# A change to a kernel

A Trainium2 kernel in raw Bass. Each change is traced through the code before it is run; then its result is given, and at the end why.

## The inputs

From the reference program:

~~~python
D_MODEL = 1024
BATCH = 1
SEQ = 512
DEPTH = 1
N_MIXERS = 2
N_META = 16
FOX_HEADS = 16
FOX_HEAD_DIM = D_MODEL // FOX_HEADS
FOX_Q_BLOCK = 128
HGRN_EXPAND = 128
HGRN_HEADS = D_MODEL // HGRN_EXPAND
HGRN_DK = HGRN_EXPAND
HGRN_DV = D_MODEL // HGRN_HEADS
HGRN_CHUNK = 64
FFN_HIDDEN = -(-8 * D_MODEL // (3 * 256)) * 256
N_FOX = (DEPTH + N_MIXERS - 1) // N_MIXERS
N_HGRN = DEPTH // N_MIXERS
EPS = 1e-6
CHUNK = 64
D_CONV = D_MODEL
CONV_K = 31
SSM_EXPAND = 2
D_INNER = SSM_EXPAND * D_MODEL
SSM_HEADDIM = 64
SSM_HEADS = D_INNER // SSM_HEADDIM
SSM_GROUPS = 4
SSM_HPG = SSM_HEADS // SSM_GROUPS
SSM_STATE = 128
SSM_CONV_K = 4
N_BRANCHES = 2
IN_GLU = 2 * D_CONV
IN_Z = D_INNER
IN_XBC = D_INNER + 2 * SSM_GROUPS * SSM_STATE
IN_DT = SSM_HEADS
IN_GATE = N_BRANCHES * D_MODEL
D_IN_PROJ = IN_GLU + IN_Z + IN_XBC + IN_DT + IN_GATE
MOE_GROUPS = 8
MOE_EXPERTS_PER_GROUP = 8
N_EXPERTS = MOE_GROUPS * MOE_EXPERTS_PER_GROUP
MOE_TOP_K = 2
D_FF_EXPERT = D_MODEL // 2
def setup_inputs(seed=0):
    out = dict(first_inputs(seed))
    for name, value in second_inputs(seed + 1).items():
        if name != "x":
            out[name + "_2"] = value
    return out
def setup_inputs(seed=0):
    import zlib
    import numpy as np
    out = dict(_drawn_inputs(seed))
    spreads = {}
    factors = {'attn_norm': 6.557,
     'ffn_norm': 3.544,
     'fox_q_norm': 8.0,
     'fox_k_norm': 8.0,
     'b_ada_2': 2.958,
     'norm1_g_2': 7.913,
     'cv_dw_b_2': 8.0,
     'cv_ln_g_2': 8.0,
     'cv_ln_b_2': 8.0,
     'ssm_conv_b_2': 8.0,
     'd_skip_2': 168.803,
     'ssm_norm_g_2': 8.0,
     'norm2_g_2': 6.317,
     'b_grp_2': 8.0,
     'b_er_2': 8.0,
     'final_g_2': 23.86}
    for name, (base, spread) in spreads.items():
        noise = np.random.default_rng([zlib.crc32(name.encode()), seed]).standard_normal(out[name].shape)
        drawn = base * np.exp(spread * noise) if base else spread * noise
        out[name] = jnp.asarray(drawn.astype(out[name].dtype))
    for name, factor in factors.items():
        out[name] = (out[name] * factor).astype(out[name].dtype)
    return out
~~~

## The kernel

This version passes the check below. Parts that the changes do not touch are left out, as marked.

~~~python
from collections import namedtuple
from contextlib import ExitStack
import numpy as np
import concourse.bass as bass
from concourse import mybir
F32 = mybir.dt.float32
U32 = mybir.dt.uint32
I32 = mybir.dt.int32
F32R = mybir.dt.float32r
ALU = mybir.AluOpType
ACT = mybir.ActivationFunctionType
AX = mybir.AxisListType.X
T = 512
NM = 16
L = T + NM
# ... lines 16 to 23 left out
CONST_COLS = [("ident", 128), ("ones", 128), ("bones", 128), ("ustrict", 128), ("cmask", 128), ("smask", 128),
# ... lines 25 to 41 left out
DMA_SEMS = ["const", "in0", "in1", "in2", "in3", "param", "ol", "c_d", "nck0", "nck1", "w0", "w1", "w2", "w3", "m0", "m1", "m2", "m3", "m4",
            "spill", "sgs0", "sgs1", "yspill", "ysp0", "ysp1", "y01", "ymix", "sgb", "x2b", "rw", "n2d0", "n2d1", "scat",
            "xg0", "xg1", "yo0", "yo1", "g2", "g2b", "acs_d", "ab0", "ab1", "ab2", "out"]
SEMS = ["sq", "sq_used", "dg", "lo_p", "lo_d", "hn", "hnm", "hn_hi", "sc", "gr_hi", "gr_lo", "gr_used",
        "nsq", "nrm", "lp_d", "lp_a", "cscan", "nckm", "qk", "sdone", "pmax", "pexp", "prec", "pnorm", "pv", "o_hi", "o_lo",
# ... lines 47 to 55 left out
class Banks:
    def __init__(self, ps, full, free):
        self.ps, self.full, self.free = ps, full, free
        self.turn, self.count, self.uses = 0, [0] * 8, {}
    def take(self, *key, bank=None, skip=()):
        if bank is None:
            while self.turn % 8 in skip:
                self.turn += 1
            bank = self.turn % 8
            self.turn += 1
# ... lines 66 to 73 left out
    def wait_ge(self, sem, value):
        if self.seen.get(id(sem), 0) < value:
            self.seen[id(sem)] = value
            self.engine.wait_ge(sem, value)
class Count:
    def __init__(self, sem):
        self.sem, self.n = sem, 0
    def next(self):
        self.n += 1
        return self.sem
# ... lines 84 to 109 left out
def bank_table(ps):
# ... lines 111 to 131 left out
    for c in range(2):
# ... lines 133 to 136 left out
        for kk in range(4):
            norm("v", 4 * c + kk, held)
# ... lines 139 to 146 left out
    ps.before = list(ps.count)
# ... lines 148 to 153 left out
    ps.turn = 0
# ... lines 155 to 423 left out
def build_program(nc, a):
    with ExitStack() as ctx:
        sem = {n: ctx.enter_context(nc.semaphore(n)) for n in DMA_SEMS + SEMS}
# ... lines 427 to 435 left out
        A = ctx.enter_context(nc.sbuf_tensor("arena", [128, 32768], F32))
# ... lines 437 to 440 left out
        CBM = ctx.enter_context(nc.sbuf_tensor("cbm", [128, 512], F32))
        ST = ctx.enter_context(nc.sbuf_tensor("stat", [128, 16], F32))
        PS = ctx.enter_context(nc.psum_tensor("ps", [128, 8, 512], F32))
        RR = parts["ring_r"]
        PSF = PS[:, :, :].rearrange("p a b -> p (a b)")
        ps = Banks(PS, full, free)
        bank_table(ps)
        def C(name, r0=0, r1=128):
            at, n = CO[name]
            return CS[r0:r1, at:at + n]
        def P(name, r0=0, r1=128):
            at, n = PO[name]
            return PR[r0:r1, at:at + n]
        def pc(name, k):
            at, _ = PO[name]
            return PR[:, at + k:at + k + 1]
        def view(off, *dims):
            v = A[:, off:off + int(np.prod(dims))]
            if len(dims) == 2:
                v = v.rearrange("p (a b) -> p a b", a=dims[0])
            return v
        def parts_at(off, n):
            return parts[f"r{off}"][:, :].rearrange("p (a b) -> p a b", a=n)
        def cols(x, a_):
            return x.rearrange("p (a b) -> p a b", a=a_)
        ident, ones, bones = C("ident"), C("ones"), C("bones")
        wf = cols(P("wf"), 8)
        loads, grans, GH, GL, ada_load, ssd_load = weight_table(a, RG, RR, wf, cols(P("wdt"), 8), sem)
        gran_done = granule_uses(ps, sem["gr_used"])
        assert len(gran_done) == len(grans)
        last_gran = {ld: t for t, (ld, _) in enumerate(grans)}
        TMP = [SCR[:, 0:528], SCR[:, 528:1056]]
        RST = SCR[:, 1056:1584]
        ACC = [RST, CBM[:, 0:512]]
        MEAN = CBM[:, :]
        SC = SCR[:, 1584:1592]
        MOD = SCR[:, 1592:1640]
        ADAP = view(30080, 1, 512)[:, 0, :]
        hT = view(0, 8, L)
        hnH, hnL = parts_at(4224, 8), parts_at(25984, 8)
        hnm = cols(CBM[:, 0:256], 8)
        kT, v = view(8448, 8, L), view(13696, 4, D)
        vm = view(31184, 1, D)[0:NM, 0, :]
        qT, gT = view(17792, 8, T), view(21888, 8, T)
        oH, oL = parts_at(8448, 8)[:, :, 0:T], parts_at(17792, 8)
        FL = view(30656, 4, L)[0:16]
        cT = FL[:, 0, :]
        NCK = [view(25984 + 1824 * i, 2, 912) for i in range(2)]
        NCK0 = cols(RG[:, WC:WC + 1824], 2)
        PB = [[SCR[:, 0:528], SCR[:, 528:1056]], [SCR[:, 1056:1584], A[:, 4224:4752]], [A[:, 4752:5280], A[:, 5280:5808]]]
        PT = [view(12672, 2, 512), view(5808, 2, 512)]
        PTM = [view(6832 + 256 * i, 2, 128)[0:NM] for i in range(2)]
        NMX, SUM = CBM[:, 256:320], CBM[:, 320:384]
        fH, fL = parts_at(4224, 8), parts_at(28672, 8)
        RB = A[:, 8320:8832]
        hidH, hidL = parts_at(12416, 12), parts_at(18560, 12)
        AD, ADS = [A[:, 26752 + 512 * i:27264 + 512 * i] for i in range(2)], A[:, 27776:28288]
        HTM = [A[:, 24704 + 512 * i:25216 + 512 * i] for i in range(4)]
        TF = HTM[2:4]
        x2 = view(28672, 8, T)
        n1H, n1L = parts_at(0, 8), parts_at(4096, 8)
        UW = T + 30
        u_rows, cv = view(8192, 8, UW), view(12528, 8, T)
        cvH, cvL = parts_at(8192, 8), parts_at(12528, 8)
        ymix = view(28672, 8, T)
        Bf, Cf, Bt = view(18432, 4, T), view(20480, 4, T), view(22528, 4, 512)
        RAW = [A[:, at:at + 515] for at in (24576, 25092, 16640)] + [SCR[:, 0:515]]
        DT = view(25632, 4, T)[0:32]
        dtT, acsT = DT[:, 0, :], DT[:, 2, :]
        ALOG = P("alog", 0, 32)
        TK = view(27680, 5, 128)
        SGS = [A[:, 17408 + 512 * i:17920 + 512 * i] for i in range(2)]
        xsf, xdt, yT = view(8192, 4, T), view(10240, 4, 512), view(28672, 8, T)
        STS = [A[:, 13312 + 512 * i:13824 + 512 * i] for i in range(3)]
        XD = [A[:, 14848 + 512 * i:15360 + 512 * i] for i in range(2)]
        EB = [A[:, at:at + 512] for at in (15872, 16384, 25632)]
        ZB = [A[:, 16896:17408], A[:, 26144:26656]]
        MB = [view(12288, 2, 512), view(17408, 2, 512), view(26656, 2, 512)]
        CB2 = cols(CBM[:, :], 1).broadcast_to([128, 2, 512])
        ymix2, x2b, y01, SG = view(24576, 8, T), view(0, 8, T), view(8192, 8, T), view(20480, 8, T)
        yH, yL = [parts_at(12288, 8), parts_at(4096, 8)], [parts_at(8192, 8), parts_at(28672, 8)]
        mH, mL = parts_at(16384, 8), parts_at(24576, 8)
        RW = view(8192, 8, 72)
        RWG, RBC = view(9584, 8, 72), A[:, 10608:10680]
        SH2, SC2 = P("mod2r")[:, 0:8], P("mod2r")[:, 8:16]
        LG = view(8768, 4, 72)
        gmax, gidx, emax, eidx, eg, el8 = (view(9088 + o, 4, 8) for o in (0, 32, 64, 96, 128, 200))
        s1, s2, gp, tmp1, tmp2 = (view(9248 + 4 * i, 4, 1) for i in (0, 1, 2, 5, 6))
        msel, OHS, POS = view(9328, 4, 64), view(10096, 4, 64), view(10352, 4, 64)
        OH = [view(9584 + 256 * i, 4, 64) for i in range(2)]
        PRE = cols(SCR[:, 1056:1376], 5)
# ... lines 532 to 545 left out
        h2t = view(4096, 4, D)
        n2t = [A[:, 1024 * tt:1024 * tt + 1024] for tt in range(4)]
        XG = [A[:, 1024 * i:1024 * (i + 1)] for i in range(2)]
        XT = [view(2048 + 1024 * i, 8, 128) for i in range(2)]
        H13 = [A[:, 8192 + 512 * i:8192 + 512 * (i + 1)] for i in range(2)]
        YO = [A[:, 9216 + 512 * i:9216 + 512 * (i + 1)] for i in range(2)]
        HT = [view(10240 + 256 * i, 4, 64) for i in range(2)]
        SL = [view(10752 + 256 * i, 4, 64) for i in range(2)]
        EW = [A[:, 12288 + WC * i:12288 + WC * (i + 1)] for i in range(3)]
        OXG, OXT = XG[0][0:BLK, :], view(2048, 8, BLK)
# ... lines 556 to 565 left out
        def per_head(row, c, g):
            at = c * 32 + 8 * g
            return TK[:, row, at:at + 8].rearrange("p (h d) -> p h d", d=1).broadcast_to([128, 8, 64])
        def pick(n, h, m):
            return C("ident", 0, n)[:, h:h + 1].broadcast_to([n, m])
# ... lines 571 to 637 left out
        def pe(e):
# ... lines 639 to 675 left out
            def filler(out, n):
                for _ in range(n):
                    e.matmul(out, ones[:, 0:64], CS[:, 0:256], start=True, stop=True)
# ... lines 679 to 685 left out
            def sums_by_token(name, off=0):
# ... lines 687 to 693 left out
                for tt in range(4):
                    at = slice(off + 128 * tt, off + 128 * tt + 128)
                    for x in both[0]:
                        m = e.matmul(u.ap[:, tt:tt + 1], x[:, at], ones[:, 0:1], start=x is both[0][0], stop=x is both[0][1])
                    if many == 2:
                        out = u.ap[:, 4 + tt:5 + tt]
                        for x in both[0]:
                            e.matmul(out, x[:, at], C("eps"), start=x is both[0][0], stop=False)
                        for x in both[1]:
                            m = e.matmul(out, x[:, at], ones[:, 0:1], start=False, stop=x is both[1][1])
                m.then_inc(u.full, 1)
                if name == "x":
                    u = ps("xq")
                    w.wait_ge(u.free, u.n)
                    for x in both[0]:
                        m = e.matmul(u.ap[0:NM, 0:1], x[:, 0:NM], ones[:, 0:1], start=x is both[0][0], stop=x is both[0][1])
                    m.then_inc(u.full, 1)
            def spread(name, *key):
# ... lines 712 to 714 left out
                e.matmul(u.ap, ones, RST[:, :T], start=True, stop=True).then_inc(u.full, 1)
            def ada_columns(n):
# ... lines 717 to 719 left out
                for j in range(4):
                    m = e.matmul(u.ap[:, j:j + 1], ADS[:, j * 128:(j + 1) * 128], ones[:, 0:1], start=True, stop=True)
# ... lines 722 to 747 left out
            e.matmul(u.ap[:, 0:NM], ones[0:NM, :], RST[0:NM, T:L], start=True, stop=True).then_inc(u.full, 1)
            fill(2, "k", 0)
            pair([ps("k", 0), ps("k", 1)], XN)
            for c in range(2):
# ... lines 752 to 758 left out
                for j in range(4):
                    m = e.matmul(u.ap[:, 16 * j:16 * j + 16], ADAP[:, j * 128:(j + 1) * 128], C("sel16"), start=True, stop=True)
# ... lines 761 to 768 left out
            for c in range(2):
                ld = grans[9 + 4 * c][0]
                meta(ps("vm", c), ld, RG[:, (ld % 2) * WC:(ld % 2 + 1) * WC].rearrange("p (k n) -> p k n", k=8))
                for kk in range(4):
                    _, wh, wl = granule()
                    for tt in range(4):
                        u = ps("v", c, tt)
                        sl = slice(tt * 128, (tt + 1) * 128)
                        if kk == 0:
                            w.wait_ge(u.free, u.n)
                        for k in range(2):
                            kx = 2 * kk + k
# ... lines 781 to 783 left out
                        if kk == 3:
# ... lines 785 to 787 left out
                    head_norm("v", 4 * c + kk)
# ... lines 789 to 791 left out
                e.matmul(u.ap[0:16], C("sel16"), ADAP, start=True, stop=True).then_inc(u.full, 1)
# ... lines 793 to 885 left out
            def conv_sum(k):
# ... lines 887 to 890 left out
                m = e.matmul(u.ap, ones, cv[:, k, :], start=k == 0, stop=k == 7)
# ... lines 892 to 894 left out
            for q in range(4):
# ... lines 896 to 899 left out
                if q == 1:
# ... lines 901 to 903 left out
                    for c in range(4):
                        m = e.transpose(u.ap[:, c * 32:c * 32 + 32], dtT[:, c * 128:(c + 1) * 128], C("ident", 0, 32)[:, 0:32])
# ... lines 906 to 922 left out
            for c in range(4):
                m = e.transpose(u.ap[0:32, c * 128:(c + 1) * 128], TK[:, 0, c * 32:(c + 1) * 32], ident)
# ... lines 925 to 938 left out
            for c in range(4):
                m = e.transpose(u.ap[:, c * 32:c * 32 + 32], acsT[:, c * 128:(c + 1) * 128], C("ident", 0, 32)[:, 0:32])
# ... lines 941 to 945 left out
            e.matmul(u.ap[:, 0:128], ident[:, 127:128].broadcast_to([128, 128]), TK[:, 1, :], start=True, stop=True).then_inc(u.full, 1)
# ... lines 947 to 1060 left out
            for nt in range(8):
                whole("mo", nt, X=XM)
                if nt == 0:
# ... lines 1064 to 1066 left out
                    for k in range(8):
                        m = e.matmul(u.ap[:, 0:72], modcol(3, k).broadcast_to([128, 128]), RW[:, k, :], start=k == 0, stop=k == 7)
# ... lines 1069 to 1085 left out
            e.matmul(u.ap[:, 0:256], C("ustrict"), OHS.rearrange("p a b -> p (a b)"), start=True, stop=False)
            e.matmul(u.ap[:, 0:256], ones, PRE[:, 0:4, :].rearrange("p a b -> p (a b)"), start=False, stop=True)
            e.matmul(u.ap[:, 256:320], ones, PRE[:, 4, :], start=True, stop=True).then_inc(u.full, 1)
# ... lines 1089 to 1126 left out
            def turn(ex):
# ... lines 1128 to 1144 left out
            for n in range(NE + 2):
# ... lines 1146 to 1150 left out
                if 1 <= n <= NE:
                    turn(n - 1)
# ... lines 1153 to 1156 left out
            def block(at, done):
                loop_wait(e, osem["gather"], done * 16)
                for k in range(8):
                    m = e.transpose(PS[:, 0, k * BLK:(k + 1) * BLK], OXG[:, k * 128:(k + 1) * 128], C("ident", 0, BLK)[:, 0:BLK])
# ... lines 1161 to 1191 left out
        def act(e):
# ... lines 1193 to 1221 left out
            def root(u, name, nk, early=True):
                if name != "x":
                    w.wait_ge(sem["dg"], diags[name] - 1)
                if early:
                    e.activation(ST[:, 12:13], C("eps"), ACT.Sqrt)
                return evict(ST[:, 0:4], u, ACT.Sqrt, src=u.ap[:, 0:4], scale=1.0 / nk, bias=C("eps"))
            def head_norm(stage, j):
                done, new = norm_at(stage, j)
                if done is not None:
                    w.wait_ge(sem["nrm"], done)
                    for seg, (s0, n) in enumerate(SEGL if done < 8 else SEGT):
                        u = ps("nm", done, seg)
                        evict(RST[:, s0:s0 + n], u, ACT.Sqrt, src=u.ap[:, :n], scale=1.0 / 64, bias=C("eps"))
                if new is not None:
                    if new < 8:
                        x, n, u = kT[:, new, :], L, ps("k", new)
# ... lines 1238 to 1253 left out
            e.activation(ST[:, 12:13], C("eps"), ACT.Sqrt)
            for k in range(8):
                w.wait_ge(sem[f"in{k // 2}"], 16)
                square_row("x", k, hT[:, k, :], L)
            split_to(0)
            root(ps("x"), "x", D, early=False)
            u = ps("xq")
            evict(ST[0:NM, 4:5], u, ACT.Sqrt, src=u.ap[0:NM, 0:1], scale=1.0 / D, bias=C("eps", 0, NM))
            split_to(1)
            for k in range(8):
                w.wait_ge(sem["hn"], k + 1)
                e.activation(hnH[:, k, :], TMP[k % 2][:, NM:L], ACT.Copy).then_inc(sem["hn_hi"], 1)
            w.wait_ge(sem["param"], 16)
            e.activation(SC, P("c"), ACT.Silu).then_inc(sem["sc"], 1)
            w.wait_ge(sem["hn"], 8)
            for c in range(2):
                split_to(4 * c + 3)
                if c:
                    to_adap(ps("km", c), ps("ks", c))
                for nt in range(4 * c, 4 * c + 4):
                    next_tile()
                    evict(kT[:, nt, NM:L], ps("k", nt), ACT.Copy)
                    head_norm("k", nt)
                    if nt == 1:
                        to_adap(ps("km", 0), ps("ks", 0))
            next_tile()
            u = ps("f", 0)
            evict(FL[:, 0, NM:L], u, ACT.Identity, src=u.ap[0:16], bias=P("bf", 0, 16))
            u = ps("f", 1)
            evict(FL[:, 0, 0:NM], u, ACT.Identity, src=u.ap[0:16, :NM], bias=P("bf", 0, 16))
            w.wait_ge(sem["lp_d"], 1)
            e.activation(FL[:, 1, :], FL[:, 1, :], ACT.Exp).then_inc(sem["lp_a"], 1)
            for c in range(2):
                split_to(used[0] + 3)
                to_adap(ps("vm", c), ps("vs", c))
                for kk in range(4):
                    next_tile()
                    if kk == 3:
                        for tt in range(4):
                            evict(v[:, tt, c * 512:(c + 1) * 512], ps("v", c, tt), ACT.Copy)
                    head_norm("v", 4 * c + kk)
            for nt in range(8):
                next_tile()
                evict(qT[:, nt, :], ps("q", nt), ACT.Copy)
                head_norm("q", nt)
            for nt in range(8):
                next_tile()
                evict(gT[:, nt, :], ps("g", nt), ACT.Sigmoid)
                if nt < 2:
                    head_norm("g", nt)
            for m in range(32 + 3):
                if 2 <= m < 34:
                    u = ps("t", m - 2)
                    at = 128 * ((m - 2) % 4 + 1)
                    if m >= 4:
                        w.wait_ge(*pv_done(m - 4))
                    w.wait_ge(u.full, u.n + 1)
                    evict(PT[m % 2][:, :, 0:at], u, ACT.Copy, src=PS[:, 4:6, 0:at])
                    u = ps("tm", m - 2)
                    evict(PTM[m % 2], u, ACT.Copy, src=cols(u.ap[0:NM, 0:256], 2))
                if m < 32:
                    ln = NM + 128 * (m % 4 + 1)
                    for hh in range(2):
                        pb, n = PB[m % 3][hh][:, :ln], 2 * m + hh
                        w.wait_ge(sem["pmax"], n + 1)
                        e.activation(pb, pb, ACT.Exp, bias=NMX[:, n:n + 1], accum_out=SUM[:, n:n + 1]).then_inc(sem["pexp"], 1)
                if m >= 3 and (m - 3) % 4 == 3:
                    i = (m - 3) // 4
                    u = ps("o", i)
                    w.wait_ge(u.free, u.n + 1)
                    e.activation(oH[:, i, :], gT[:, i, :], ACT.Copy).then_inc(sem["o_hi"], 1)
            def square_after(u, name, k, src):
                w.wait_ge(u.free, u.n + 1)
                square_row(name, k, src, T)
            def high_fn(k):
                w.wait_ge(sem["hn"], 8 + k + 1)
                e.activation(fH[:, k, :], TF[k % 2], ACT.Copy).then_inc(sem["hn_hi"], 1)
            for nt in range(8):
                next_tile()
                if nt >= 2:
                    square_after(ps("op", nt - 2), "fn", nt - 2, hT[:, nt - 2, NM:L])
                if nt >= 1:
                    high_fn(nt - 1)
            square_after(ps("op", 6), "fn", 6, hT[:, 6, NM:L])
            high_fn(7)
            square_after(ps("op", 7), "fn", 7, hT[:, 7, NM:L])
            split_to(used[0] + 3)
            root(ps("fn"), "fn", D)
            evict(RB, ps("fnb"), ACT.Copy)
            def squares_fin(k):
                square_after(ps("fo", 1, k), "fin", k, hT[:, k, NM:L])
                square_row("fin", k, hT[:, k, NM:L], T, 1, pc("final_norm", k))
            for half, (k0, nk) in enumerate(HALVES):
# ... lines 1347 to 1363 left out
            e.activation(ST[:, 12:13], C("eps"), ACT.Sqrt)
# ... lines 1365 to 1367 left out
            e.activation(ST[:, 4:8], u.ap[:, 4:8], ACT.Sqrt, scale=1.0 / D, bias=C("eps2"))
            evict(ST[:, 8:12], u, ACT.Sqrt, src=u.ap[:, 0:4], scale=1.0 / D, bias=C("eps"))
# ... lines 1370 to 1384 left out
            for q in range(4):
# ... lines 1386 to 1393 left out
                if q == 3:
                    w.wait_ge(sem["lp_d"], 2)
                    e.activation(TK[:, 1, :], TK[:, 1, :], ACT.Exp).then_inc(sem["lp_a"], 1)
# ... lines 1397 to 1438 left out
            evict(TK[:, 1, :], u, ACT.Copy, src=u.ap[:, 0:128])
# ... lines 1440 to 1445 left out
            evict(TK[:, 2, :], u, ACT.Copy, src=u.ap[:, 0:128])
            next_tile()
            w.wait_ge(sem["tk_d"], 1)
            e.activation(TK[:, 3, :], TK[:, 3, :], ACT.Exp).then_inc(sem["tk2"], 1)
            e.activation(TK[:, 4, :], TK[:, 2, :], ACT.Exp).then_inc(sem["tk2"], 1)
# ... lines 1451 to 1462 left out
            def pair_a(g, i):
# ... lines 1464 to 1466 left out
                for hh in range(2):
                    for c in range(4):
                        sl, at = slice(c * 128, (c + 1) * 128), c * 32 + 2 * p + hh
                        e.activation(m[:, hh, sl], m[:, hh, sl], ACT.Relu, bias=TK[:, 1, at:at + 1], scale=-1.0).then_inc(sem["mrel"], 1)
# ... lines 1471 to 1575 left out
            e.activation(ST[:, 12:13], C("eps"), ACT.Sqrt)
# ... lines 1577 to 1602 left out
            for n in range(NE + 1):
                if n == 2:
                    for i in range(2):
                        w.wait_ge(sem[f"n2d{i}"], 32)
                        at = 2 * D + 512 * i
                        e.dma_start(G2[64 * i:64 * i + 64, :], a["g2_d"][:, at:at + 512].broadcast_to([64, 512])).then_inc(sem["g2b"], 16)
                    e.dma_start(FG, a["final_g"].broadcast_to([128, D])).then_inc(sem["param"], 16)
# ... lines 1610 to 1623 left out
            e.activation(SS, C("tok"), ACT.Sqrt).then_inc(sem["fc_a"], 1)
# ... lines 1625 to 1628 left out
            for tt in range(4):
# ... lines 1630 to 1633 left out
                e.activation(SS[:, tt:tt + 1], SS[:, tt:tt + 1], ACT.Sqrt, scale=1.0 / D, bias=C("eps")).then_inc(sem["fc_a"], 1)
# ... lines 1635 to 1637 left out
        def dve(e):
            w = Once(e)
            d = Count(sem["dve_c"])
            def last():
                w.wait_ge(d.sem, d.n)
# ... lines 1643 to 1647 left out
            def diagonal(r):
                return e.tensor_tensor(cols(RST[:, :T], 4), cols(ident, 1).broadcast_to([128, 4, 128]),
                                       r.rearrange("p (a b) -> p a b", b=1).broadcast_to([128, 4, 128]), ALU.mult).then_inc(sem["dg"], 1)
# ... lines 1651 to 1656 left out
                return ub.ap
            def add_squares(name, k, n=T, i=0):
                rows0, adds0, nk = sums[name]
                many = n_sums.get(name, 1)
                w.wait_ge(sem["sq"], rows0 + many * k + i + 1)
                if k >= 2:
                    w.wait_ge(sem["sq_used"], adds0 + many * (k - 2) + i + 1)
                acc = ACC[i][:, :n]
                e.tensor_tensor(acc, acc, square_of(name, k, i)[:, :n], ALU.add).then_inc(sem["sq_used"], 1)
            def low(name, k, dst, src, hi, hi_sem, value):
                w.wait_ge(hi_sem, value)
                e.tensor_tensor(dst, src, hi.bitcast(F32), ALU.subtract).then_inc(lows[name, k][0], 1)
            def head_norm(stage, j):
                i = norm_at(stage, j)[0]
                if i is None:
                    return
                k = i < 8
                x, gain, n = (kT[:, i, :], pc("kg", 0), L) if k else (qT[:, i - 8, :], pc("qg", 0), T)
                root_inverse([ps("nm", i, seg) for seg in range(2 if k else 1)], n)
                w.wait_ge(sem["param"], 16)
                e.scalar_tensor_tensor(x, x, gain, RST[:, :n], ALU.mult, ALU.mult).then_inc(sem["nrm"], 1)
            def two_back():
                w.wait_ge(d.sem, d.n - 1)
            def ada(n):
                i, aw = ada_load[n]
                w.wait_ge(sem["sc"], 1)
                w.wait_ge(loads[i].slot, loads[i].value)
                for k in range(8):
                    acc = AD[k % 2]
                    if k < 2:
                        e.tensor_scalar(acc, aw[:, k, :], SC[:, k:k + 1], None, ALU.mult).then_inc(d.next(), 1)
                    else:
                        two_back()
                        e.scalar_tensor_tensor(acc, aw[:, k, :], SC[:, k:k + 1], acc, ALU.mult, ALU.add).then_inc(d.next(), 1)
                last()
                e.tensor_tensor(ADS, AD[0], AD[1], ALU.add).then_inc(sem["adv"], 1)
            def mod(n):
                u = ps("adb", n)
                w.wait_ge(u.full, u.n + 1)
                o = PO["bada"][0] + 4 * n
                e.tensor_tensor(MOD[:, 4 * n:4 * n + 4], u.ap[:, 0:4], PR[:, o:o + 4], ALU.add).then_inc(u.free, 1)
            def log1p_exp(z, u):
# ... lines 1699 to 1705 stand in the diff
                e.reciprocal(s, s).then_inc(d.next(), 1)
                last()
                e.tensor_tensor(u, u, s, ALU.mult).then_inc(d.next(), 1)
                last()
# ... lines 1710 to 1718 stand in the diff
                e.tensor_scalar(q, q, 2.0, None, ALU.mult).then_inc(d.next(), 1)
                last()
            e.memset(hnm[:, :, NM:32], 0.0).then_inc(d.next(), 1)
            for k in range(1, 7):
                add_squares("x", k, L)
            u, ub, um = ps("x"), ps("xb"), ps("xm")
            w.wait_ge(u.free, u.n + 1)
            e.reciprocal(ST[:, 0:4], ST[:, 0:4]).then_inc(d.next(), 1)
            w.wait_ge(ps("xq").free, ps("xq").n + 1)
            e.reciprocal(ST[0:NM, 4:5], ST[0:NM, 4:5]).then_inc(d.next(), 1)
            last()
            diagonal(ST[:, 0:4])
            e.tensor_scalar(RST[0:NM, T:L], C("ident", 0, NM)[:, 0:NM], ST[0:NM, 4:5], None, ALU.mult).then_inc(sem["dg"], 1)
            w.wait_ge(sem["param"], 16)
            w.wait_ge(ub.full, ub.n + 1)
            w.wait_ge(um.full, um.n + 1)
            def low_x(k):
                if k in on_dve["x"]:
                    low("x", k, hnL[:, k, :], TMP[k % 2][:, NM:L], hnH[:, k, :], sem["hn_hi"], k + 1)
            for k in range(8):
                if k >= 2:
                    w.wait_ge(*lows["x", k - 2])
                e.scalar_tensor_tensor(TMP[k % 2][:, NM:L], hT[:, k, NM:L], pc("attn_norm", k), ub.ap, ALU.mult, ALU.mult).then_inc(sem["hn"], 1)
                e.scalar_tensor_tensor(hnm[:, k, 0:NM], hT[:, k, 0:NM], pc("attn_norm", k), um.ap[:, 0:NM], ALU.mult, ALU.mult).then_inc(sem["hnm"], 1)
                if k >= 1:
                    low_x(k - 1)
            w.wait_ge(sem["hn"], 8)
            e.sem_inc(ub.free, 1)
            w.wait_ge(sem["hnm"], 8)
            e.sem_inc(um.free, 1)
            low_x(7)
            e.tensor_scalar(pc("qg", 0), pc("qg", 0), 0.125, None, ALU.mult).then_inc(d.next(), 1)
            for c in range(2):
                for nt in range(4 * c, 4 * c + 4):
                    head_norm("k", nt)
                u = ps("ks", c)
                w.wait_ge(u.full, u.n + 1)
                e.tensor_copy(kT[:, 4 * c:4 * c + 4, 0:NM], cols(u.ap[:, 0:64], 4)).then_inc(u.free, 1)
            for i in range(2):
# ... lines 1758 to 1771 stand in the diff
            for nt in range(8):
                head_norm("q", nt)
            for nt in range(2):
                head_norm("g", nt)
            w.wait_ge(sem["nrm"], 16)
            w.wait_ge(ps("g", 7).full, ps("g", 7).n + 1)
            for m in range(32 + 3):
                if m < 32:
                    i, qt = divmod(m, 4)
                    ln = NM + 128 * (qt + 1)
                    if m >= 3:
                        ut = ps("tm", m - 3)
                        w.wait_ge(ut.full, ut.n + 1)
                    w.wait_ge(sem["nckm"], i + 1)
                    w.wait_ge(sem["qk"], m + 1)
                    for hh in range(2):
                        pb, lf, at = PB[m % 3][hh], nck(i)[:, hh, :], 1024 * hh
                        e.tensor_tensor(pb[:, 0:ln - 128], PSF[:, at:at + ln - 128], lf[:, 0:ln - 128], ALU.add).then_inc(d.next(), 1)
                        ins = e.tensor_tensor(pb[:, ln - 128:ln], PSF[:, at + ln - 128:at + ln], lf[:, 400 + 128 * qt:528 + 128 * qt], ALU.add)
                        ins.then_inc(sem["sdone"] if hh else d.next(), 1)
                if 1 <= m < 33:
                    w.wait_ge(sem["pexp"], 2 * m)
                    e.reciprocal(SUM[:, 2 * m - 2:2 * m], SUM[:, 2 * m - 2:2 * m]).then_inc(sem["prec"], 1)
                if m < 32:
                    last()
                    w.wait_ge(sem["sdone"], m + 1)
                    for hh in range(2):
                        n = 2 * m + hh
                        e.tensor_reduce(NMX[:, n:n + 1], PB[m % 3][hh][:, :ln], AX, ALU.max, negate=True).then_inc(sem["pmax"], 1)
                if m >= 3 and (m - 3) % 4 == 3:
                    i = (m - 3) // 4
                    u, ug = ps("o", i), ps("g", i)
                    w.wait_ge(ug.free, ug.n + 1)
                    w.wait_ge(u.full, u.n + 1)
                    e.tensor_tensor(gT[:, i, :], u.ap, gT[:, i, :], ALU.mult).then_inc(u.free, 1)
            def low_fn(k):
                if k in on_dve["fn"]:
                    low("fn", k, fL[:, k, :], TF[k % 2], fH[:, k, :], sem["hn_hi"], 8 + k + 1)
            for nt in range(8):
                u = ps("op", nt)
                w.wait_ge(u.full, u.n + 1)
                e.tensor_tensor(hT[:, nt, NM:L], hT[:, nt, NM:L], u.ap, ALU.add).then_inc(u.free, 1)
# ... lines 1814 to 1816 left out
                e.tensor_scalar(TF[nt % 2], hT[:, nt, NM:L], pc("ffn_norm", nt), None, ALU.mult).then_inc(sem["hn"], 1)
# ... lines 1818 to 1833 left out
            for half, (k0, nk) in enumerate(HALVES):
# ... lines 1835 to 1850 left out
                for nt in range(8):
# ... lines 1852 to 1855 left out
                    e.tensor_tensor(hT[:, nt, NM:L], hT[:, nt, NM:L], u.ap, ALU.add).then_inc(u.free, 1)
# ... lines 1857 to 1860 left out
                    if half == 1:
                        w.wait_ge(u.free, u.n + 1)
                        e.tensor_scalar(x2[:, nt, :], hT[:, nt, NM:L], pc("final_norm", nt), None, ALU.mult).then_inc(sem["x2"], 1)
# ... lines 1864 to 1876 left out
            def low_n1(k):
                w.wait_ge(sem["n1_hi"], k + 1)
                e.scalar_tensor_tensor(n1L[:, k, :], TMP[k % 2][:, :T], modcol(0, k), n1H[:, k, :].bitcast(F32), ALU.add, ALU.subtract).then_inc(lows["n1", k][0], 1)
# ... lines 1880 to 1902 left out
            w.wait_ge(u.full, u.n + 1)
            e.memset(u_rows[:, :, 0:30], 0.0).then_inc(sem["uzero"], 1)
            for i in range(3):
                e.memset(RAW[i][:, 0:3], 0.0).then_inc(d.next(), 1)
            w.wait_ge(sem["n1_hi"], 8)
            for k in (6, 7):
                w.wait_ge(*lows["n1", k])
            e.memset(RAW[3][:, 0:3], 0.0).then_inc(d.next(), 1)
            last()
            accs = [ps("taps", j).ap for j in range(2)]
            for j in range(2):
                u = ps("taps", j)
                w.wait_ge(u.free, u.n)
                e.sem_inc(u.full, 1)
            for q in range(4):
                pair = 2 * q, 2 * q + 1
                w.wait_ge(sem["uzero"], 1)
                for nt in pair:
                    ua, ub = ps("ua", nt), ps("ub", nt)
                    dst = u_rows[:, nt, 30:UW]
                    w.wait_ge(ua.free, ua.n + 1)
                    w.wait_ge(ub.full, ub.n + 1)
                    e.tensor_tensor(dst, dst, ub.ap, ALU.mult).then_inc(ub.free, 1)
                if q == 3:
                    short_conv(2 * q, [Cf[:, nt - 4, :] for nt in pair], accs)
                    w.wait_ge(sem["xbc"], 8)
                for i in range(31):
                    for nt, acc in zip(pair, accs):
                        w0 = PO["cvw"][0] + 31 * nt + i
                        if i == 0:
                            w.wait_ge(ps("ub", nt).free, ps("ub", nt).n + 1)
                            m = e.tensor_scalar(acc, u_rows[:, nt, 0:T], PR[:, w0:w0 + 1], pc("cvb", nt), ALU.mult, ALU.add)
                        else:
                            two_back() if i < 30 or nt % 2 == 0 else last()
                            m = e.scalar_tensor_tensor(acc if i < 30 else cv[:, nt, :], u_rows[:, nt, i:i + T], PR[:, w0:w0 + 1], acc, ALU.mult, ALU.add)
                        m.then_inc(d.next() if i < 30 else sem["cv"], 1)
                w.wait_ge(sem["cv"], 2 * q + 2)
                if q < 3:
                    short_conv(2 * q, [(Bf, Cf)[nt // 4][:, nt % 4, :] for nt in pair], accs)
                if q == 1:
                    u = ps("dtt")
                    w.wait_ge(u.full, u.n + 1)
                    e.tensor_copy(TK[:, 0, :], u.ap[:, 0:128]).then_inc(u.free, 1)
# ... lines 1946 to 1952 stand in the diff
                e.sem_inc(ps("taps", j).free, 1)
            u = ps("acc")
            w.wait_ge(sem["alog"], 1)
            w.wait_ge(u.full, u.n + 1)
            e.tensor_scalar(DT[:, 1, :], u.ap[0:32], ALOG, -1.0, ALU.mult, ALU.mult).then_inc(u.free, 1)
            u = ps("red")
            w.wait_ge(u.free, u.n + 1)
            w.wait_ge(sem["cv"], 8)
            for k in range(8):
                e.tensor_tensor(cv[:, k, :], cv[:, k, :], MEAN, ALU.subtract).then_inc(sem["cvc"], 1)
                if k >= 2:
                    add_squares("ln", k - 1)
            w.wait_ge(ps("acc").free, ps("acc").n + 1)
            for c in range(4):
                sl = slice(c * 128, (c + 1) * 128)
                e.tensor_tensor_scan(DT[:, 2, sl], C("ones", 0, 32), DT[:, 1, sl], 0.0, ALU.mult, ALU.add).then_inc(sem["acs"], 1)
            ub = ps("lnb")
            w.wait_ge(sem["cvc"], 8)
            r = factors(ps("ln"), ub, ST[:, 0:4])
            for k in range(10):
                if k < 8:
                    e.tensor_tensor(cv[:, k, :], cv[:, k, :], r, ALU.mult).then_inc(sem["cvn"], 1)
                if k == 8:
                    w.wait_ge(sem["cvn"], 8)
                    e.sem_inc(ub.free, 1)
                if k - 2 in on_dve["ln"]:
                    j = k - 2
                    low("ln", j, cvL[:, j, :], cv[:, j, :], cvH[:, j, :], sem["cv_hi"], j + 1)
            for n in (8, 10):
                for i in range(4):
                    for nt in (n, n + 1):
                        u, acc = ps("xbc", nt), RAW[nt % 2][:, 3:3 + T]
                        s0 = PO["scw"][0] + 4 * (nt - 8)
                        if i == 0:
                            w.wait_ge(sem["xbc"], n)
                            w.wait_ge(u.full, u.n + 1)
                            e.tensor_scalar(acc[:, 0:3], ones[:, 0:3], pc("scb", nt - 8), None, ALU.mult).then_inc(d.next(), 1)
                            m = e.tensor_scalar(acc[:, 3:T], u.ap[:, 0:T - 3], PR[:, s0:s0 + 1], pc("scb", nt - 8), ALU.mult, ALU.add)
                        else:
                            two_back() if i < 3 or nt == n else last()
                            dst = (u.ap if i == 3 else acc)[:, 3 - i:T]
                            m = e.scalar_tensor_tensor(dst, u.ap[:, 0:T - 3 + i], PR[:, s0 + i:s0 + i + 1], acc[:, 3 - i:T], ALU.mult, ALU.add)
                        m.then_inc(d.next() if i < 3 else sem["xbc"], 1)
            for nt in range(8):
# ... lines 1997 to 2000 left out
                if nt == 1:
                    for name in ("sb", "sc"):
                        w.wait_ge(ps(name).free, ps(name).n + 1)
                    e.tensor_tensor(TK[:, 3, :], TK[:, 2, :], TK[:, 1, :], ALU.subtract).then_inc(sem["tk_d"], 1)
# ... lines 2005 to 2062 left out
            for g in range(4):
                u = ps("cb", g)
                w.wait_ge(u.full, u.n + 1)
                sm = cols(C("smask"), 1).broadcast_to([128, 4, 128])
# ... lines 2067 to 2127 left out
            e.tensor_tensor(RWG, RW, SC.rearrange("p (a b) -> p a b", b=1).broadcast_to([128, 8, 72]), ALU.mult).then_inc(sem["rwg"], 1)
# ... lines 2129 to 2139 left out
            bc = lambda x, n: x.broadcast_to([128, 4, n])
# ... lines 2141 to 2160 left out
            e.tensor_tensor(eg, LG[:, :, 0:8], bc(gmax[:, :, 0:1], 8), ALU.subtract).then_inc(sem["rt_d"], 1)
            last()
            e.tensor_tensor(el8, cols(C("iota8"), 1).broadcast_to([128, 4, 8]), bc(gidx[:, :, 0:1], 8), ALU.is_equal).then_inc(d.next(), 1)
            last()
            for tt in range(4):
                e.tensor_tensor(cols(msel[:, tt, :], 8), cols(LG[:, tt, 8:72], 8),
                                el8[:, tt, :].rearrange("p (a b) -> p a b", b=1).broadcast_to([128, 8, 8]), ALU.mult).then_inc(d.next(), 1)
# ... lines 2168 to 2182 left out
            i64 = cols(C("iota64"), 1).broadcast_to([128, 4, 64])
# ... lines 2184 to 2193 left out
            for i in range(2):
                val = C("val")[:, 4 * i:4 * i + 4].rearrange("p (a b) -> p a b", b=1)
# ... lines 2196 to 2203 left out
            places = C("iota64").rearrange("p (o b a) -> p o a b", o=1, b=4).broadcast_to([128, 4, 16, 4])
            for i, seat in enumerate((tmp1, tmp2)):
                two_back() if i == 0 else last()
                e.tensor_tensor(SEAT[:, i].rearrange("p t (a b) -> p t a b", b=4), places,
                                seat.rearrange("p t (a b) -> p t a b", b=1).broadcast_to([128, 4, 16, 4]), ALU.is_equal).then_inc(sem["seat"], 1)
# ... lines 2209 to 2222 left out
            e.scalar_tensor_tensor(YF, u.ap[:, 0:NE], C("half"), EMPTY, ALU.add, ALU.add).then_inc(u.free, 1)
# ... lines 2224 to 2231 left out
            e.tensor_tensor_scan(INC, ones[:, 0:64], NB, 0.0, ALU.mult, ALU.add).then_inc(d.next(), 1)
            last()
            e.tensor_tensor(VV, INC, NB, ALU.subtract).then_inc(d.next(), 1)
            last()
            e.tensor_scalar(VV, VV, float(BLK), -float(BLK), ALU.mult, ALU.add).then_inc(d.next(), 1)
            e.tensor_scalar(NB, INC, C("tok")[:, 0:1], None, ALU.is_le).then_inc(d.next(), 1)
            last()
            e.tensor_reduce(KEEP[:, 24:25], NB, AX, ALU.add).then_inc(sem["kp"], 1)
            vb = cols(VV, 1).broadcast_to([128, 4, 64])
# ... lines 2241 to 2252 left out
            e.tensor_scalar(VALU[:, 0, 0:4], C("tok"), 0.0, None, ALU.add).then_inc(sem["slot"], 1)
            e.tensor_scalar(VALU[:, 0, 4:8], C("tok"), 0.0, None, ALU.add).then_inc(sem["slot"], 1)
            e.tensor_scalar(VALU[:, 1, :], C("val"), -1.0, None, ALU.add).then_inc(sem["slot"], 1)
            e.tensor_scalar(VALU[:, 2, :], C("val"), 1023.0, None, ALU.add).then_inc(sem["slot"], 1)
# ... lines 2257 to 2264 left out
            e.tensor_tensor(eg, emax, bc(emax[:, :, 0:1], 8), ALU.subtract).then_inc(sem["rt_d"], 1)
# ... lines 2266 to 2280 left out
            def by_row(x, n):
                return x.rearrange("p (a b) -> p a b", b=1).broadcast_to([128, x.shape[1], n])
# ... lines 2283 to 2339 left out
        def pool(e):
            w = Once(e)
            t_next = [0]
            def split_to(last):
                while t_next[0] <= min(last, len(grans) - 1):
# ... lines 2345 to 2347 left out
                    e.tensor_tensor(GL[t], grans[t][1], GH[t].bitcast(F32), ALU.subtract).then_inc(sem["gr_lo"], 1)
# ... lines 2349 to 2353 left out
            def low(dst, src, hi, hi_sem, value, done):
                w.wait_ge(hi_sem, value)
                e.tensor_tensor(dst, src, hi.bitcast(F32), ALU.subtract).then_inc(done, 1)
# ... lines 2357 to 2361 left out
            for name in ("tok_d", "row0_d", "row1_d"):
                e.dma_start(a[name].rearrange("(p n) o -> p (n o)", p=128), ones[:, 0:OVER * BLK // 128].bitcast(U32)).then_inc(sem["ol"], 16)
            split_to(1)
            normed_low("x", 8, lambda k: hnL[:, k, :], lambda k: TMP[k % 2][:, NM:L], lambda k: hnH[:, k, :], sem["hn_hi"])
            split_to(3)
            tiles(8 + 1 + 8 + 8 + 5)
            mask = cols(C("cmask"), 1).broadcast_to([128, 4, 128])
# ... lines 2369 to 2462 left out
                e.sem_inc(osem["next"], 1)
            over_blocks(e, over_count(e), block)
        def sp(e):
            w = Once(e)
            pairs_after = dict(zip(ssd_load[1:] + [ssd_load[-1] + 1], ((0, 1, 2, 3), (4, 5), (6, 7), (8, 9), (10, 11), (12, 13), (14,), (15,))))
            def spread(p):
# ... lines 2469 to 2480 left out
                e.dma_start(MB[p % 3], rows[:, 2 * p:2 * p + 2].broadcast_to([128, 2, T])).then_inc(done, 16)
                for hh in range(2):
                    e.dma_start(EB[p % 3][64 * hh:64 * hh + 64, :], a["acs_d"][2 * p + hh:2 * p + hh + 1].broadcast_to([64, T])).then_inc(done, 16)
# ... lines 2484 to 2489 left out
            def nck_rows(p):
                for at, c0, n in ((0, 0, 400), (400, NM, T)):
                    src = a["c_d"].rearrange("(o h) n -> o h n", o=1)[:, 2 * p:2 * p + 2, c0:c0 + n].broadcast_to([128, 2, n])
                    e.dma_start(nck(p)[:, :, at:at + n], src).then_inc(sem[f"nck{p % 2}"], 16)
            for i, ld in enumerate(loads):
# ... lines 2495 to 2497 left out
                if i == 9:
                    w.wait_ge(sem["c_d"], 16)
# ... lines 2500 to 2508 left out
                if i == 5:
                    w.wait_ge(sem["cscan"], 1)
                    e.dma_start(a["c_d"], cT).then_inc(sem["c_d"], 16)
# ... lines 2512 to 2536 left out
                loop_wait(e, osem["next"], done)
# ... lines 2538 to 2549 left out
            e.sem_inc(osem["next"], 1)
            over_blocks(e, n, block)
            e.wait_ge(osem["next"], n + 1)
# ... lines 2553 to 2565 left out
def shape_constants():
# ... lines 2567 to 2572 left out
    put("ones", 1.0)
# ... lines 2574 to 2588 left out
def lay_params(x):
# ... lines 2590 to 2615 left out
    put("rb", np.broadcast_to(np.concatenate([x["b_grp_2"][0], x["b_er_2"][0]])[None], (128, 72)))
# ... lines 2617 to 2619 left out
def arrays(x):
    xt = np.concatenate([x["meta_tokens"], x["x"][0]], axis=0)
    return {
        "consts": shape_constants(),
        "params": lay_params(x),
        "xT": np.ascontiguousarray(xt.T.reshape(8, 128, L).transpose(1, 0, 2)),
# ... lines 2626 to 2631 left out
def declare(nc, arr):
    a = {k: nc.dram_tensor("in_" + k, v.shape, mybir.dt.from_np(v.dtype), kind="ExternalInput").ap() for k, v in arr.items()}
    a["out"] = nc.dram_tensor("out_0", (T, D), F32, kind="ExternalOutput").ap()
    for name, shape, dt in (("c_d", (16, L), F32), ("acs_d", (32, T), F32), ("x2_d", (128, 8, T), F32), ("ymix_d", (128, 8, T), F32), ("y01_d", (128, 8, T), F32), ("sg_d", (128, 8, T), F32), ("n2_d", (T, D), F32), ("g2_d", (1, 3 * D), F32),
# ... lines 2636 to 2647 left out
~~~

## The check

Each version is built for the chip and then run in the instruction-level simulator with its race detector on. The run must end, and the outputs must be finite and agree with the reference within bounds. A version can fail by a data race, a semaphore race, a deadlock, NaN or inf, wrong values, a read of memory that it has not written, or a refusal by the build. The simulator fills memory that was never written with NaN and refuses most reads of bytes that still belong to an earlier tile.

## Change 1, to the kernel above

~~~diff
--- before.py
+++ after.py
@@ -1699,7 +1699,7 @@
                 e.tensor_scalar(u, z, -1.0, None, ALU.mult).then_inc(d.next(), 1)
                 last()
                 e.tensor_tensor(u, u, z, ALU.min).then_inc(sem["lp_d"], 1)
-            def log1p_rest(u, s, q, turn):
+            def log1p_ratio(u, s, q, turn):
                 w.wait_ge(sem["lp_a"], turn)
                 e.tensor_scalar(s, u, 2.0, None, ALU.add).then_inc(d.next(), 1)
                 last()
@@ -1710,9 +1710,11 @@
                 e.tensor_tensor(s, u, u, ALU.mult).then_inc(d.next(), 1)
                 last()
                 e.tensor_scalar(q, s, 1.0 / 17, None, ALU.mult).then_inc(d.next(), 1)
-                for c in (15, 13, 11, 9, 7, 5, 3):
+            def log1p_terms(s, q, *terms):
+                for c in terms:
                     last()
                     e.scalar_tensor_tensor(q, q, 1.0 / c, s, ALU.add, ALU.mult).then_inc(d.next(), 1)
+            def log1p_end(u, q):
                 last()
                 e.scalar_tensor_tensor(q, q, 1.0, u, ALU.add, ALU.mult).then_inc(d.next(), 1)
                 last()
@@ -1758,14 +1760,23 @@
                 u = ps("f", i)
                 w.wait_ge(u.free, u.n + 1)
             log1p_exp(FL[:, 0, :], FL[:, 1, :])
-            log1p_rest(FL[:, 1, :], FL[:, 2, :], FL[:, 3, :], 1)
-            e.scalar_tensor_tensor(FL[:, 1, :], FL[:, 0, :], 0.0, FL[:, 3, :], ALU.min, ALU.subtract).then_inc(d.next(), 1)
-            last()
-            e.tensor_tensor_scan(cT, C("ones", 0, 16)[:, 0:1].broadcast_to([16, L]), FL[:, 1, :], 0.0, ALU.mult, ALU.subtract).then_inc(sem["cscan"], 1)
-            w.wait_ge(sem["cscan"], 1)
+            def forget_part(j):
+                if j == 4:
+                    log1p_ratio(FL[:, 1, :], FL[:, 2, :], FL[:, 3, :], 1)
+                if j == 5:
+                    log1p_terms(FL[:, 2, :], FL[:, 3, :], 15, 13, 11, 9)
+                if j == 6:
+                    log1p_terms(FL[:, 2, :], FL[:, 3, :], 7, 5, 3)
+                if j == 7:
+                    log1p_end(FL[:, 1, :], FL[:, 3, :])
+                    e.scalar_tensor_tensor(FL[:, 1, :], FL[:, 0, :], 0.0, FL[:, 3, :], ALU.min, ALU.subtract).then_inc(d.next(), 1)
+                    last()
+                    e.tensor_tensor_scan(cT, C("ones", 0, 16)[:, 0:1].broadcast_to([16, L]), FL[:, 1, :], 0.0, ALU.mult, ALU.subtract).then_inc(sem["cscan"], 1)
+                    w.wait_ge(sem["cscan"], 1)
             for c in range(2):
                 for kk in range(4):
                     head_norm("v", 4 * c + kk)
+                    forget_part(4 * c + kk)
                 u = ps("vs", c)
                 w.wait_ge(u.full, u.n + 1)
                 e.tensor_copy(vm[:, c * 512:(c + 1) * 512], u.ap[0:16]).then_inc(u.free, 1)
@@ -1946,7 +1957,9 @@
                     w.wait_ge(u.free, u.n + 1)
                     log1p_exp(TK[:, 0, :], TK[:, 1, :])
                 if q == 2:
-                    log1p_rest(TK[:, 1, :], TK[:, 2, :], TK[:, 3, :], 2)
+                    log1p_ratio(TK[:, 1, :], TK[:, 2, :], TK[:, 3, :], 2)
+                    log1p_terms(TK[:, 2, :], TK[:, 3, :], 15, 13, 11, 9, 7, 5, 3)
+                    log1p_end(TK[:, 1, :], TK[:, 3, :])
                     e.scalar_tensor_tensor(TK[:, 0, :], TK[:, 0, :], 0.0, TK[:, 3, :], ALU.max, ALU.add).then_inc(sem["acs"], 1)
             w.wait_ge(sem["xbc"], 8)
             for j in range(2):
~~~

### Trace

1. The hunks, in order.
 - Hunk 1 renames `log1p_rest` to `log1p_ratio(u, s, q, turn)`.
 - Hunk 2 cuts the rest of that body into `log1p_terms(s, q, *terms)` and `log1p_end(u, q)`. It touches u, s, q and the DVE counter `dve_c`.
 - Hunk 3 removes the forget-gate chain that stood before the `"v"` loop: ratio, series, min/subtract, scan into `cT`, `cscan` wait. It becomes `forget_part(j)`, called after each `head_norm("v", 4 * c + kk)`. Buffers are FL rows 0 to 3. Semaphores are `lp_a`, `dve_c` and `cscan`.
 - Hunk 4 rewrites the q == 2 call on TK rows 1 to 3 as three calls.

2. Hunks 1, 2 and 4: is the series still the same? The old loop ran c over 15, 13, 11, 9, 7, 5, 3. The TK call passes those seven terms in that order, each with `last()` in front, then `log1p_end`, which opens with `last()`. The arithmetic and the waits of the TK chain are unchanged, and nothing stands between its three calls. Closed.

3. Hunk 3, the series itself: j = 5 gives 15, 13, 11, 9 and j = 6 gives 7, 5, 3. No term is lost. Each first operation of a part begins with `last()`, so q written in an earlier part is waited for. The wait `w.wait_ge(sem["lp_a"], turn)` moves to j = 4. The values j = 0 to 3 do nothing, and 4 to 7 are all reached because c = 1 covers 4 + kk.

4. Does delaying `cscan` close a cycle? SP has `if i == 5: w.wait_ge(sem["cscan"], 1)`. The new scan comes after the DVE wait on `ps("vs", 0).full`, which needs the first v weights. The k and v tiles use granules 0 to 16 with the f granule among them. `grans[9 + 4 * c][0]` names the load for each v half, and with four granules per load for k and v those loads come before load 5. The load table itself is left out, but the printed lines show no cycle.

5. Where do the FL rows lie? `FL = view(30656, 4, L)[0:16]` with L = 528, on partitions 0 to 15:
 - row 0: 30656 to 31184
 - row 1: 31184 to 31712
 - row 2: 31712 to 32240
 - row 3: 32240 to 32768

 The neighbour in the same loop is `vm = view(31184, 1, D)[0:NM, 0, :]`, columns 31184 to 32208, also partitions 0 to 15. So vm lies over FL rows 1 and 2. Its first half, 31184 to 31696, is `FL[:, 1, 0:512]`. Its second half, 31696 to 32208, is the last 16 columns of row 1 and the first 496 of row 2.

6. When is vm written? At the end of each c: `e.tensor_copy(vm[:, c * 512:(c + 1) * 512], u.ap[0:16]).then_inc(u.free, 1)`. In the old order the scan was finished, with `w.wait_ge(sem["cscan"], 1)`, before either copy, so the FL rows were dead. The new order on DVE is:
 - j = 0 to 3: `forget_part` does nothing
 - copy of vm half 0 into 31184 to 31696
 - j = 4: `log1p_ratio(FL[:, 1, :], ...)` reads row 1
 - j = 5, 6, 7: terms, end, scan
 - copy of vm half 1

 Row 1 holds ACT's `e.activation(FL[:, 1, :], FL[:, 1, :], ACT.Exp)`, still unread when the half 0 copy lands. The exponentials in columns 0 to 511 are lost.

7. Is the copy ordered against its neighbours? After it, `head_norm("v", 4)` runs. The k norms are eight. The q norms need q tiles, which come later, and `for nt in range(2): head_norm("g", nt)` finishes the last two q norms, so the q norms trail by about two stages. If no k norm is left for stage 4, `if i is None: return` leaves there. The table `norm_at` is left out, but q cannot be normed there. In that case what follows is `w.wait_ge(sem["lp_a"], 1)`, an increment by ACT's Exp, which says nothing about the copy. Then `e.tensor_scalar(s, u, 2.0, None, ALU.add)` reads row 1.

8. Does anything wait for the copy? It increments `u.free` of `ps("vs", 0)`, not `dve_c`, and DVE does not wait on that semaphore there. `log1p_ratio` has no `last()` of its own before its first operation. The Trainium skill's Vector engine text says that the pipeline drain does not make a same-engine read-after-write safe without a semaphore, and that stale columns were measured. The kernel follows that rule elsewhere, with waits such as `last()` or `two_back()` between dependent operations. So, if stage 4 has no norm work, a DVE write and the next DVE read of 31184 to 31696 have no ordering: a data race.

9. The copy against ACT's Exp, which writes the same bytes: DVE has not waited on `lp_a` when it issues the copy. A path does exist. ACT issues Exp, later `to_adap(ps("vm", 0), ps("vs", 0))`; PE then multiplies ADAP, and DVE waits for `vs` full. It rests on ACT finishing in its queue order; the skill calls ScalarE's queue strict FIFO. This pair is weaker than that of step 8.

10. Later consequences, if the run went on. `log1p_ratio` would compute vm / (vm + 2). Entries of vm near -2 give ratios far above 1 and a series in high powers, so inf is possible. Otherwise `cT` is merely wrong. Row 1 is then overwritten by the ratio and by the min/subtract, so vm half 0 no longer holds meta-token values when the attention reads it. The copy of half 1 comes after the `cscan` wait, when row 2 is dead, and does no harm by itself.

11. Weighing. The overlap of vm with FL row 1 is certain on every schedule. The first event is the vm half 0 copy followed by the read in `log1p_ratio` on the same engine, unordered if stage 4 has no norm work, which the race detector should report. If the detector accepted same-engine order, wrong values or inf would follow from the lost exponentials and the destroyed vm. The forecast is failure, first as a data race.

Verdict before the run: it fails with a data race (chance of passing: 3 in 100).

### Result

The version produced NaN or inf.

~~~text
NonfiniteError: arena has 1 nonfinite elements, 0.011837121212121212%
~~~

## Trying a fix

Step 6 found this fault: vm half 0 lands on live `FL[:, 1, 0:512]`. The message's 1 nonfinite element at 0.011837% means 1 of 8448, that is 16 x 528, one FL row operation. The forget parts must finish before that copy.

~~~diff
--- before.py
+++ after.py
@@ -1762,11 +1762,11 @@
             log1p_exp(FL[:, 0, :], FL[:, 1, :])
             def forget_part(j):
-                if j == 4:
+                if j == 0:
                     log1p_ratio(FL[:, 1, :], FL[:, 2, :], FL[:, 3, :], 1)
-                if j == 5:
+                if j == 1:
                     log1p_terms(FL[:, 2, :], FL[:, 3, :], 15, 13, 11, 9)
-                if j == 6:
+                if j == 2:
                     log1p_terms(FL[:, 2, :], FL[:, 3, :], 7, 5, 3)
-                if j == 7:
+                if j == 3:
                     log1p_end(FL[:, 1, :], FL[:, 3, :])
                     e.scalar_tensor_tensor(FL[:, 1, :], FL[:, 0, :], 0.0, FL[:, 3, :], ALU.min, ALU.subtract).then_inc(d.next(), 1)
~~~

The four parts now run after v stages 0 to 3, and the `cscan` wait precedes both vm copies, as in the passing kernel. No bank is held longer than before except by the chain itself, and `cscan` comes earlier than in the failing version, so a new cycle is unlikely. A left-out wait that relied on the chain preceding the first v norms is the remaining risk, and it looks small. Chance of passing: 92 in 100.

The patched version passed the check.

The run confirms the new order; it was not made on a chip. The chain and its `cscan` wait now precede both `vm` copies, so neither copy lands on a live row; the columns still overlap. It gives up spreading the parts over the second v half. "The forget parts must finish before that copy" is too strong: columns apart for `FL` and `vm` would also do. "one FL row operation" is likely; the message names none.

## Why change 1 failed

By the printed views and DVE's program order, a write may reuse a row's bytes only after that row's last read. Before the change, `w.wait_ge(sem["cscan"], 1)` stood before both copies and covered row 1. In the failing version a `vm` value near -2 likely made the ratio huge and the series overflow. A chip would be harmed too (not run): the copy destroys the input there as well.

The trace in hindsight. Steps 5, 6 and 10 reached the cause, and step 10 named values near -2 and inf. Step 11 ranked wrongly: "which the race detector should report". It took `head_norm("v", 4)` for a call that returns at once; in the whole kernel it does a k norm after the copy, with a `last()` before `log1p_ratio` reads row 1, so the pair is ordered. The message shows a nonfinite element and no race. Whether the detector accepts DVE program order is not shown.

Two smaller slips did not change the outcome. Step 3's "Each first operation of a part begins with `last()`" holds for j = 5, 6 and 7 only, since `log1p_ratio` opens with the wait on `lp_a`, as step 8 says. Step 6's "the FL rows were dead" holds for rows 1 to 3 only, since row 0 is `cT`, which `vm` does not touch.

Step 10's inf should have been weighed as the likelier event once the copy is ordered before the read: 16 x 512 = 8192 overwritten values go through a reciprocal and a 17th power, so a single one close enough to -2 suffices. That was visible in `log1p_ratio` and `log1p_terms`. The patched version does not have the pair of step 8, because `log1p_ratio` now comes before the copy, with the `cscan` wait between them.

To carry over. When a chain is moved later past other writes, compare the column ranges of its live buffers with every write it now follows. Where an overwritten input feeds a reciprocal and high powers, and waits order the overwrite before the read, expect inf rather than a same-engine race report.
